# A change to a kernel

A Trainium2 kernel in Tile. Each change is traced through the code before it is run; then its result is given, and at the end why.

## The inputs

From the reference program:

~~~python
D_MODEL = 1024
BATCH = 1
SEQ = 256
DEPTH = 2
MLA_HEADS = 6
MLA_NOPE = 64
MLA_ROPE = 32
MLA_V = 64
MLA_Q_RANK = 256
MLA_KV_RANK = 128
ATTN_Q_BLOCK = 128
RET_HEADS = 5
RET_DK = 64
RET_DV = 64
RET_CHUNK = 128
MOBA_HEADS = 5
MOBA_DH = 64
MOBA_BLOCK = 256
MOBA_TOPK = 3
MOBA_Q_CHUNK = 64
ROPE_THETA = 10000.0
LN_EPS = 1e-5
RMS_EPS = 1e-6
D_FF = 2816
N_EXPERTS = 8
TOP_K = 2
D_FF_EXPERT = 3584
DN_ALPHA = (2 * DEPTH) ** 0.25
DN_BETA = (8 * DEPTH) ** -0.25
W_MLA_OUT = MLA_HEADS * MLA_V
W_RET_OUT = RET_HEADS * RET_DV
W_MOBA_OUT = MOBA_HEADS * MOBA_DH
MIX_WIDTH = W_MLA_OUT + W_RET_OUT + W_MOBA_OUT
IN_SIZES = (MLA_Q_RANK, MLA_KV_RANK, MLA_ROPE,
            RET_HEADS * RET_DK, RET_HEADS * RET_DK, RET_HEADS * RET_DV, RET_HEADS * RET_DV,
            MOBA_HEADS * MOBA_DH, MOBA_HEADS * MOBA_DH, MOBA_HEADS * MOBA_DH)
D_IN = sum(IN_SIZES)
N_DENSE = (DEPTH + 1) // 2
N_MOE = DEPTH // 2
kernel_name = "hymba_mla_retnet_moba_deepnorm_moe"
~~~

The reference program's inputs, by name, type and shape:

~~~text
x: float32 [1, 256, 1024]
ln_emb_g: float32 [1024]
ln_emb_b: float32 [1024]
w_in: float32 [2, 1024, 2656]
q_norm_g: float32 [2, 256]
kv_norm_g: float32 [2, 128]
w_uq: float32 [2, 256, 576]
w_ukv: float32 [2, 128, 768]
beta_mla: float32 [2, 384]
beta_moba: float32 [2, 320]
w_o: float32 [2, 1024, 1024]
ln1_g: float32 [2, 1024]
ln1_b: float32 [2, 1024]
ffn_w_gate: float32 [1, 1024, 2816]
ffn_w_up: float32 [1, 1024, 2816]
ffn_w_down: float32 [1, 2816, 1024]
router: float32 [1, 1024, 8]
exp_w_gate: float32 [1, 8, 1024, 3584]
exp_w_up: float32 [1, 8, 1024, 3584]
exp_w_down: float32 [1, 8, 3584, 1024]
ln2_g: float32 [2, 1024]
ln2_b: float32 [2, 1024]
~~~

## The kernel

This version passes the check below. Parts that the changes do not touch are left out, as marked.

~~~python
import math
from contextlib import ExitStack
import numpy as np
import concourse.bass as bass
import concourse.tile as tile
from concourse import mybir
# ... lines 7 to 12 stand in the diff
PS = bass.MemoryType.PSUM
P = 128
D = 1024
S = 256
KD = D // P
DEPTH = 2
HA, HB, HC = 6, 5, 5
NOPE, ROPE, DV = 64, 32, 64
D_FF = 2816
NE = 8
FE = 3584
ALPHA = (2 * DEPTH) ** 0.25
# ... lines 25 to 31 stand in the diff
GU_CH = D_FF // 256
FM = FE // 512
IN_A = 0
IN_QK = IN_A + 8 * W_A
# ... lines 36 to 43 left out
C_AL = C_MA + 256
C_DE = C_AL + HC * 256
C_CS = C_DE + HB * 256
C_CB = C_CS + 256
C_SB = C_CB + 2 * 64
C_CA = C_SB + 2 * 64
C_SA = C_CA + 2 * 32
C_ALL = C_SA + 2 * 32
M_ID = 0
M_IO = M_ID + 128
M_UT = M_IO + 128
M_ON = M_UT + 128
M_E8 = M_ON + 128
M_ALL = M_E8 + 8
V_LN = 0
V_Q = V_LN + 5 * 16
V_KV = V_Q + 2 * 2
V_BE = V_KV + 2
V_ALL = V_BE + 2 * 8
@with_exitstack
def trunk(ctx: ExitStack, tc: tile.TileContext, x, consts, mconsts, vecs, lnrows, w_in, w_uq, w_ukv, w_o,
          ffn_gu, ffn_dn, router, e_gate, e_up, e_down, out):
# ... lines 66 to 73 stand in the diff
        return pool.tile([P, 512], F32, tag="acc" if pool is acc else "wps", name=name)
    mc = cpool.tile([P, M_ALL], F32, name="mc")
    vec = cpool.tile([P, V_ALL], F32, name="vec")
# ... lines 77 to 87 stand in the diff
        nc.scalar.copy(hi[:, :n], src)
        (lo_eng or nc.vector).tensor_tensor(lo[:, :n], src, hi.bitcast(F32)[:, :n], ALU.subtract)
# ... lines 90 to 93 left out
        nc.tensor.matmul(o, alo, bhi, start=False, stop=stop)
    def transpose(o, src):
# ... lines 96 to 134 stand in the diff
        def proj_tok(off, n, post, kq=2, tt_outer=False, raw=None):
            raw = chunk(w_in[l, :, off:off + 8 * n], 8 * n) if raw is None else raw
            bs = [bank(acc, "pj") for _ in range(2)]
# ... lines 138 to 155 left out
        def proj_feat(off, nt, kq, post):
# ... lines 157 to 159 left out
            for k in range(8):
                if k % kq == 0:
                    hi, lo = split(raw[:, k * n:(k + kq) * n], kq * n)
                for t in range(nt):
# ... lines 164 to 168 left out
                    nc.tensor.matmul(o, lo[:, c], xhi[:, k, :], start=False, stop=(k == 7 and last))
            post(bs)
        cn = pool.tile([P, 2, 416], F32, tag="cn", name="cn")
        kp = pool.tile([P, 2, 128], F32, tag="kp", name="kp")
# ... lines 173 to 179 stand in the diff
            nc.vector.tensor_scalar(ms[:, 0:1], ss[:, 0:1], 1.0 / 256, RMS_EPS, ALU.mult, ALU.add)
            nc.vector.tensor_scalar(ms[:, 1:2], ss[:, 1:2], 1.0 / 128, RMS_EPS, ALU.mult, ALU.add)
            rs = small.tile([P, 2], F32, tag="rs2", name="rs2")
            rpow(rs, ms, 2)
            nc.vector.tensor_scalar_mul(cn[:, tt, 0:256], ps[:, 0:256], rs[:, 0:1])
# ... lines 185 to 204 stand in the diff
            for i, b in enumerate(bs):
                o = mqk[:, 2 * i:2 * i + 2, :].rearrange("p a b -> p (a b)")
                if i % 2:
                    nc.vector.tensor_copy(o, b)
                else:
                    nc.scalar.copy(o, b)
        def post_QK4(bs):
# ... lines 212 to 220 stand in the diff
        for k in range(2):
            for tt in range(2):
                transpose(b1[:, k * 256 + tt * P:k * 256 + (tt + 1) * P], cn[:, tt, k * P:(k + 1) * P])
# ... lines 224 to 226 left out
        for tt in range(2):
            transpose(b2[:, tt * P:(tt + 1) * P], cn[:, tt, 256:384])
        for tt in range(2):
            transpose(b2[:, 256 + tt * P:256 + (tt + 1) * P], kp[:, tt, :])
        nc.vector.tensor_scalar_mul(ckT, b2[:, 0:256], vec[:, V_KV + l:V_KV + l + 1])
        kT = pool.tile([P, HA, 256], F32, tag="kT", name="kT")
        nc.scalar.copy(kT[64:128, :, :], b2[64:128, 256:512].unsqueeze(1).to_broadcast([64, HA, 256]))
        qT = pool.tile([P, HA, 256], F32, tag="qT", name="qT")
# ... lines 235 to 246 left out
        va = pool.tile([P, 2, 384], F32, tag="va", name="va")
        for tt in range(2):
# ... lines 249 to 257 left out
        def softmax_head(h, qT_, kT_, vt, tab, scale, og):
# ... lines 259 to 261 left out
            sm = pool.tile([P, 384], F32, tag="sm", name="sm", bufs=2)
            pr = pool.tile([P, 384], F32, tag="pr", name="pr", bufs=2)
# ... lines 264 to 285 left out
            nc.vector.tensor_tensor(og[:, :, h, :], o, ri.unsqueeze(2).to_broadcast([P, 2, 64]), ALU.mult)
        mix = [cpool.tile([P, D], F32, tag="r", name="mix", bufs=2) for _ in range(2)]
        def rms_group(og, W, moff):
# ... lines 289 to 295 stand in the diff
                rs = small.tile([P, 1], F32, tag="rsg", name="rsg")
                rpow(rs, ms, 1)
                nc.vector.tensor_scalar_mul(mix[tt][:, moff:moff + W], ov, rs)
# ... lines 299 to 311 left out
        oa = pool.tile([P, 2, HA, 64], F32, tag="oa", name="oa")
# ... lines 313 to 315 left out
        rqk = pool.tile([P, 2, 640], F32, tag="uq", name="rqk")
# ... lines 317 to 320 left out
            t12 = pool.tile([P, 2, 5, 64], F32, tag="cn", name="rt", bufs=1)
# ... lines 322 to 335 left out
        rT = pool.tile([P, 5, 256], F32, tag="mqk", name="rT")
        rk4 = pool.tile([64, 256], F32, tag="mk4", name="rk4")
# ... lines 338 to 352 left out
        for h in range(HB):
# ... lines 354 to 357 left out
            nc.vector.tensor_tensor(pT[:, 0:256], b[:, 0:256], cst[:, C_DE + 256 * h:C_DE + 256 * (h + 1)], ALU.mult)
            nc.vector.tensor_tensor(pT[:, 256:384], b[:, 256:384], cst[:, C_DE + 256 * h:C_DE + 256 * h + P], ALU.mult)
            o = pv(b, pT, rv, h)
            nc.scalar.copy(ob_[:, :, h, :], o)
            for tt in range(2):
                st = small.tile([P, 6], F32, tag="gst", name="gst")
                nc.vector.bn_stats(st, ob_[:, tt, h, :])
                nc.vector.bn_aggr(gmv[:, tt, h, :], st)
        for tt in range(2):
            ve = small.tile([P, 5], F32, tag="gve", name="gve")
            nc.vector.tensor_scalar_add(ve, gmv[:, tt, :, 1], RMS_EPS)
            rs = small.tile([P, 5], F32, tag="grs", name="grs")
            rpow(rs, ve, 5)
            og = ob_[:, tt]
# ... lines 372 to 379 stand in the diff
                for j, k in enumerate(ks):
                    transpose(pt[:, j * P:(j + 1) * P], mix[tt][:, k * P:(k + 1) * P])
                for j, k in enumerate(ks):
                    be = vec[:, V_BE + 8 * l + k:V_BE + 8 * l + k + 1]
                    hv = mhi[:, k, qs[tt]]
                    nc.scalar.activation(hv, pt[:, j * P:(j + 1) * P], AF.Copy, scale=be)
                    nc.vector.scalar_tensor_tensor(mlo[:, k, qs[tt]], pt[:, j * P:(j + 1) * P], be,
# ... lines 387 to 393 stand in the diff
                    for k in ks:
                        cs = slice(n * 512, n * 512 + 512)
# ... lines 396 to 410 stand in the diff
                hts[x][j // 11] = pool.tile([P, 11, S], F32R, tag="h%s%d" % (("hi", "lo")[x], j // 11), name="ht")
            return hts[x][j // 11][:, j % 11, :]
        ob = [[bank(acc, "fo") for _ in range(2)] for _ in range(2)]
        def gu(c):
            raw = chunk(ffn_gu[c], 4096)
# ... lines 416 to 428 left out
                sg = pool.tile([P, 256], F32, tag="sg", name="sg", bufs=2)
                nc.scalar.activation(sg, bs[j][:, 0:256], AF.Silu)
                hh = pool.tile([P, 256], F32, tag="hh", name="hh", bufs=2)
# ... lines 432 to 435 left out
        def down(js):
            sp = {}
            for j in js:
                c = j // 4
                if c not in draw:
                    nj = min(4, 22 - 4 * c)
                    draw[c] = chunk(ffn_dn[:, 4096 * c:4096 * c + 1024 * nj], 1024 * nj)
                sp[j] = split(draw[c][:, (j % 4) * D:(j % 4 + 1) * D], D)
            for tt in range(2):
                t_ = slice(tt * P, (tt + 1) * P)
                for n in range(2):
                    for j in js:
                        cs = slice(n * 512, n * 512 + 512)
# ... lines 449 to 559 stand in the diff
            for tt in range(2):
                for j in range(2):
                    nc.vector.tensor_scalar(pm[:, tt, j * P:(j + 1) * P], iota, posm[:, tt, 2 * pr + j:2 * pr + j + 1],
                                            None, ALU.is_equal)
            pmf = pm.bitcast(F32)
            xgs = [[pool.tile([P, KD, P], F32R, tag=t, name=t, bufs=3) for t in ("xgh", "xgl")] for j in range(2)]
            for k2 in range(4):
                for hl, src in enumerate((xth, xtl)):
# ... lines 568 to 574 left out
                    for j in range(2):
                        o = xgs[j][hl][:, 2 * k2:2 * k2 + 2, :]
                        if j == 0:
# ... lines 578 to 583 stand in the diff
                b = bank(acc, "gsb")
                for tt in range(2):
                    nc.tensor.matmul(b[:, 256:264], pmf[:, tt, j * P:(j + 1) * P], gates[:, tt, :], start=(tt == 0), stop=False)
# ... lines 587 to 595 left out
        def gate_up(e, m, xg):
            xgh, xgl = xg[0], xg[1]
            bs = []
            for w in (e_gate, e_up):
                raw = mchunk(w[e, m])
                b = bank(wps, "eg")
                for k in range(KD):
                    if k % 2 == 0:
                        hi, lo = msplit(raw[:, k * 512:(k + 2) * 512])
# ... lines 605 to 625 stand in the diff
                    cs = slice(n * 512, n * 512 + 512)
                    mm3(yb[n], hth[:, j, :], htl[:, j, :], hi[:, cs], lo[:, cs], m == 0 and j == 0, m == FM - 1 and j == 3)
        def scatter(e, yb, xg):
# ... lines 629 to 635 stand in the diff
                ys_.append((yh, yl))
            for tt in range(2):
                for n in range(2):
                    b = bank(acc, "sc")
                    nc.tensor.matmul(b, pT[:, tt, :], ys_[n][0], start=True, stop=False)
# ... lines 641 to 646 stand in the diff
        for e in range(NE):
            for m in range(FM):
# ... lines 649 to 654 stand in the diff
                    if m == 0:
                        ys[e] = [bank(acc, "y") for _ in range(2)]
                    down(e, m, hh, ys[e])
# ... lines 658 to 664 stand in the diff
                nc.vector.tensor_copy(pc2, posm[:, :, bass.ds(e, 1)])
                gc2 = pool.tile([P, 2, 1], F32, tag="gc2", name="gc2")
                nc.vector.tensor_copy(gc2, gates[:, :, bass.ds(e, 1)])
# ... lines 668 to 680 left out
                xg2 = pool.tile([P, KD, P], F32, tag="xgh", name="xg2", bufs=3)
# ... lines 682 to 693 left out
                for m in range(FM):
                    bs = []
                    for w in (e_gate, e_up):
                        raw = raws.tile([P, 4096], F32, tag="raw", name="raw")
                        nc.sync.dma_start(raw, w[bass.ds(e, 1), m].rearrange("o p c -> (o p) c"))
                        b = bank(wps, "eg2")
# ... lines 700 to 713 stand in the diff
                    for j in range(4):
                        for n in range(2):
# ... lines 716 to 773 stand in the diff
    i = np.arange(P)[:, None].astype(np.float64)
    j = np.arange(256)[None, :].astype(np.float64)
    ok = j <= 128 + i
    c[:, C_MA:C_MA + 256] = np.where(ok, 0.0, NEG)
    for h in range(HC):
        sl = 2.0 ** (-8.0 * (h + 1.0) / HC)
        c[:, C_AL + 256 * h:C_AL + 256 * (h + 1)] = np.where(ok, -sl * 8.0 * (128 + i - j), NEG)
    for h in range(HB):
        lg = math.log(1.0 - 2.0 ** (-5.0 - h))
        c[:, C_DE + 256 * h:C_DE + 256 * (h + 1)] = np.where(j >= i, np.exp(lg * np.maximum(j - i, 0.0)) / 8.0, 0.0)
    def tabs(dim):
        pos = np.arange(S, dtype=f)
        inv = (f(10000.0) ** (-np.arange(0, dim, 2, dtype=f) / f(dim))).astype(f)
        ang = (pos[:, None] * inv[None, :]).astype(f)
        return np.cos(ang.astype(np.float64)).astype(f), np.sin(ang.astype(np.float64)).astype(f)
    ca, sa = tabs(ROPE)
    cb, sb = tabs(64)
    c[0:64, C_CS:C_CS + 256] = 1.0
    c[64:80, C_CS:C_CS + 256] = ca.T
    c[80:96, C_CS:C_CS + 256] = ca.T
    c[96:112, C_CS:C_CS + 256] = -sa.T
    c[112:128, C_CS:C_CS + 256] = sa.T
    for tt in range(2):
        t = slice(tt * P, (tt + 1) * P)
        c[:, C_CB + 64 * tt:C_CB + 64 * tt + 64] = np.concatenate([cb[t], cb[t]], 1)
        c[:, C_SB + 64 * tt:C_SB + 64 * tt + 64] = np.concatenate([-sb[t], sb[t]], 1)
        c[:, C_CA + 32 * tt:C_CA + 32 * tt + 32] = np.concatenate([ca[t], ca[t]], 1)
# ... lines 801 to 807 stand in the diff
    return c, m
def _kp(a):
    k = a.shape[0] // P
    return np.ascontiguousarray(a.reshape(k, P, a.shape[1]).transpose(1, 0, 2))
def _layout(i):
    x = i["x"][0]
    c, m = _constants()
    vecs = np.zeros((P, V_ALL), np.float32)
    lns = [(i["ln_emb_g"], i["ln_emb_b"])]
    for l in range(DEPTH):
        lns.append((i["ln1_g"][l], i["ln1_b"][l]))
        lns.append((i["ln2_g"][l], i["ln2_b"][l]))
    for n, (g, b) in enumerate(lns):
        vecs[:, V_LN + 16 * n:V_LN + 16 * n + 8] = g.reshape(8, P).T
# ... lines 822 to 832 left out
        rq, rk, rv, rg, mq, mk, mv = [w[:, o + 320 * t:o + 320 * (t + 1)] for t in range(7)]
        parts = [w[:, :416], np.concatenate([mq[:, :256], mk[:, :256]], 1),
                 np.concatenate([mq[:, 256:], mk[:, 256:]], 1), mv, rq, rk, rv, rg]
# ... lines 836 to 858 left out
    arrays, args = {}, []
# ... lines 860 to 868 left out
~~~

## The check

Each version is built for the chip and then run in the instruction-level simulator with its race detector on. The run must end, and the outputs must be finite and agree with the reference within bounds. A version can fail by a data race, a semaphore race, a deadlock, NaN or inf, wrong values, a read of memory that it has not written, or a refusal by the build. The simulator fills memory that was never written with NaN and refuses most reads of bytes that still belong to an earlier tile. Tile gives a tile its slot at its first write; tiles of one tag take their slots in the order in which the code first writes them, while other ready work may be reordered; a deadlock over slots is found when the kernel is built.

## Change 1, to the kernel above

~~~diff
--- before.py
+++ after.py
@@ -7,6 +7,7 @@
 from concourse._compat import with_exitstack
 F32 = mybir.dt.float32
 F32R = mybir.dt.float32r
+BF16 = mybir.dt.bfloat16
 AF = mybir.ActivationFunctionType
 ALU = mybir.AluOpType
 AX = mybir.AxisListType
@@ -25,7 +26,7 @@
 LN_EPS = 1e-5
 RMS_EPS = 1e-6
 NEG = -1.0e30
-RAW0, RAW2 = 4, 1
+RAW0, RAW2, SPL = 3, 2, 5
 POOL_LO = 8
 W_A = 416
 W_R = 320
@@ -66,8 +67,8 @@
     nc = tc.nc
     cpool = ctx.enter_context(tc.tile_pool(name="cpool", bufs=1))
     raws = ctx.enter_context(tc.tile_pool(name="raws", bufs=RAW0))
-    spl = ctx.enter_context(tc.tile_pool(name="spl", bufs=4))
-    small = ctx.enter_context(tc.tile_pool(name="small", bufs=4))
+    spl = ctx.enter_context(tc.tile_pool(name="spl", bufs=SPL))
+    small = ctx.enter_context(tc.tile_pool(name="small", bufs=3))
     acc = ctx.enter_context(tc.tile_pool(name="acc", bufs=4, space=PS))
     wps = ctx.enter_context(tc.tile_pool(name="wps", bufs=4, space=PS))
     def bank(pool, name):
@@ -77,11 +78,17 @@
     mhalf = cpool.tile([P, 8], F32, name="mhalf")
     nc.vector.memset(mhalf, -0.5)
     ident = mc[:, M_ID:M_ID + 128]
+    utb = cpool.tile([P, P], BF16, name="utb")
+    onb = cpool.tile([P, P], BF16, name="onb")
     def load(t, src):
         nc.sync.dma_start(t, src)
         return t
-    def chunk(src, n, pool=raws):
-        return load(pool.tile([P, 4096], F32, tag="raw", name="raw")[:, :n], src)
+    def chunk(src, n, pool=raws, parts=1):
+        t = pool.tile([P, 4096], F32, tag="raw", name="raw")
+        w = n // parts
+        for i in range(parts):
+            nc.sync.dma_start(t[:, i * w:(i + 1) * w], src[:, i * w:(i + 1) * w])
+        return t
     def split(src, n, lo_eng=None):
         hi = spl.tile([P, 1024], F32R, tag="whi", name="whi")
         lo = spl.tile([P, 1024], F32R, tag="wlo", name="wlo")
@@ -96,39 +103,38 @@
         nc.tensor.transpose(o, src, ident)
     def rpow(o, src, n):
         nc.gpsimd.tensor_tensor(o, src, mhalf[:, :n], ALU.pow)
-    def ln_stats(r):
-        st = small.tile([P, 2, 6], F32, tag="st", name="st")
-        for h in range(2):
-            nc.vector.bn_stats(st[:, h, :], r[:, h * 512:(h + 1) * 512])
-        mv = small.tile([P, 2], F32, tag="mv", name="mv")
-        nc.vector.bn_aggr(mv, st.rearrange("p a b -> p (a b)"))
-        ve = small.tile([P, 1], F32, tag="ve", name="ve")
-        nc.vector.tensor_scalar_add(ve, mv[:, 1:2], LN_EPS)
-        rs = small.tile([P, 1], F32, tag="rs", name="rs")
-        rpow(rs, ve, 1)
-        return mv, rs
     def ln_rows(pool, i, tags, bufs=1):
         return [load(pool.tile([P, D], F32, tag=t, name="gb", bufs=bufs), lnrows[2 * i + n:2 * i + n + 1, :].partition_broadcast(P))
                 for n, t in enumerate(tags)]
-    def gbv(i, k):
-        return vec[:, V_LN + 16 * i + k:V_LN + 16 * i + k + 1], vec[:, V_LN + 16 * i + 8 + k:V_LN + 16 * i + 9 + k]
-    def ln_to_T(xts, r, tt, i, xhi, xlo, xn):
-        mv, rs = ln_stats(r)
-        nc.vector.tensor_scalar(xn, r, mv[:, 0:1], rs[:, 0:1], ALU.subtract, ALU.mult)
+    def ln_sum(r, src, ps, sums):
+        for n in range(2):
+            cs = slice(n * 512, (n + 1) * 512)
+            nc.vector.scalar_tensor_tensor(r[:, cs], src[:, cs], ALPHA, ps[n], ALU.mult, ALU.add, accum_out=sums[:, n:n + 1])
+    def ln_core(r, sums, gb, t, o, jk):
+        g, b = gb
+        nm = small.tile([P, 1], F32, tag="nm", name="nm")
+        nc.vector.tensor_scalar(nm, sums[:, 0:1], sums[:, 1:2], -1.0 / D, ALU.add, ALU.mult)
+        ss = small.tile([P, 1], F32, tag="lss", name="lss")
+        nc.scalar.activation(jk, r, AF.Square, bias=nm, accum_out=ss)
+        nc.vector.scalar_tensor_tensor(t, r, nm, g, ALU.add, ALU.mult)
+        ve = small.tile([P, 1], F32, tag="ve", name="ve")
+        nc.gpsimd.tensor_scalar(ve, ss, 1.0 / D, LN_EPS, ALU.mult, ALU.add)
+        rs = small.tile([P, 1], F32, tag="rs", name="rs")
+        rpow(rs, ve, 1)
+        for n in range(2):
+            cs = slice(n * 512, (n + 1) * 512)
+            nc.vector.scalar_tensor_tensor(o[:, cs], t[:, cs], rs, b[:, cs], ALU.mult, ALU.add)
+    def to_T(src, tt, xhi, xlo):
+        t_ = slice(tt * P, (tt + 1) * P)
         for q in range(2):
             pt = bank(wps, "pt")
             for j in range(4):
-                transpose(pt[:, j * P:(j + 1) * P], xn[:, (4 * q + j) * P:(4 * q + j + 1) * P])
-            xt = xts[:, q, :]
+                transpose(pt[:, j * P:(j + 1) * P], src[:, (4 * q + j) * P:(4 * q + j + 1) * P])
             ks = slice(4 * q, 4 * q + 4)
-            t_ = slice(tt * P, (tt + 1) * P)
-            for j in range(4):
-                g, b = gbv(i, 4 * q + j)
-                nc.scalar.activation(xhi[:, 4 * q + j, t_], pt[:, j * P:(j + 1) * P], AF.Identity, bias=b, scale=g)
-                nc.vector.tensor_scalar(xt[:, j * P:(j + 1) * P], pt[:, j * P:(j + 1) * P], g, b, ALU.mult, ALU.add)
-            nc.vector.tensor_tensor(xlo[:, ks, t_], xt.rearrange("p (a b) -> p a b", b=P), xhi.bitcast(F32)[:, ks, t_],
-                                    ALU.subtract)
-    def mixer(l, pool, cst, xhi, xlo, xres, finish):
+            pv_ = pt.rearrange("p (a b) -> p a b", b=P)
+            nc.scalar.copy(xhi[:, ks, t_], pv_)
+            nc.vector.tensor_tensor(xlo[:, ks, t_], pv_, xhi.bitcast(F32)[:, ks, t_], ALU.subtract)
+    def mixer(l, pool, cst, xhi, xlo, xres, raw):
         qs = [slice(tt * P, (tt + 1) * P) for tt in range(2)]
         def kx(k, tt):
             return xhi[:, k, qs[tt]], xlo[:, k, qs[tt]]
@@ -173,7 +179,7 @@
         nc.gpsimd.memset(kp, 0.0)
         def post_A(tt, ps):
             ss = small.tile([P, 2], F32, tag="ss", name="ss")
-            jk = pool.tile([P, 384], F32, tag="jk", name="jk", bufs=1)
+            jk = pool.tile([P, D], BF16, tag="oa", name="jk")
             nc.scalar.activation(jk[:, 0:256], ps[:, 0:256], AF.Square, accum_out=ss[:, 0:1])
             nc.scalar.activation(jk[:, 256:384], ps[:, 256:384], AF.Square, accum_out=ss[:, 1:2])
             ms = small.tile([P, 2], F32, tag="ms", name="ms")
@@ -185,20 +191,14 @@
             nc.vector.tensor_scalar_mul(cn[:, tt, 256:384], ps[:, 256:384], rs[:, 1:2])
             ca = cst[:, C_CA + 32 * tt:C_CA + 32 * tt + 32]
             sa = cst[:, C_SA + 32 * tt:C_SA + 32 * tt + 32]
-            t1 = small.tile([P, 32], F32, tag="kr1", name="kr1")
-            t2 = small.tile([P, 32], F32, tag="kr2", name="kr2")
+            t1 = small.tile([P, 32], F32, tag="kr1", name="kr1", bufs=2)
+            t2 = small.tile([P, 32], F32, tag="kr2", name="kr2", bufs=2)
             nc.vector.tensor_tensor(t1, ps[:, 384:416], ca, ALU.mult)
             nc.vector.tensor_tensor(t2[:, 0:16], ps[:, 400:416], sa[:, 0:16], ALU.mult)
             nc.vector.tensor_tensor(t2[:, 16:32], ps[:, 384:400], sa[:, 16:32], ALU.mult)
             nc.gpsimd.tensor_tensor(kp[:, tt, 64:96], t1, t2, ALU.add)
             nc.gpsimd.tensor_tensor(kp[:, tt, 96:128], t1, t2, ALU.add)
-        raw = chunk(w_in[l, :, IN_A:IN_A + 8 * W_A], 8 * W_A)
-        if l == 0:
-            load(cst, consts)
         proj_tok(IN_A, W_A, post_A, tt_outer=True, raw=raw)
-        uq = load(pool.tile([P, 2, HA, 128], F32, tag="uq", name="uq"), w_uq[l])
-        ukv = load(pool.tile([P, 768], F32, tag="ukv", name="ukv"), w_ukv[l])
-        finish()
         mqk = pool.tile([P, 5, 256], F32, tag="mqk", name="mqk")
         mk4 = pool.tile([64, 256], F32, tag="mk4", name="mk4")
         def post_QK(bs):
@@ -212,9 +212,13 @@
             nc.vector.tensor_copy(mqk[0:64, 4, :], bs[0][0:64, 0:256])
             nc.scalar.copy(mk4, bs[0][64:128, 0:256])
         proj_feat(IN_QK, 4, 2, post_QK)
+        if l == 0:
+            load(cst, consts)
         proj_feat(IN_QK4, 1, 8, post_QK4)
         mv = pool.tile([P, 2, W_R], F32, tag="mv_", name="mv_")
         proj_tok(IN_MV, W_R, lambda tt, ps: nc.scalar.copy(mv[:, tt, :], ps[:, :W_R]), kq=3)
+        uq = load(pool.tile([P, 2, HA, 128], F32, tag="uq", name="uq"), w_uq[l])
+        ukv = load(pool.tile([P, 768], F32, tag="ukv", name="ukv"), w_ukv[l])
         cqT = pool.tile([P, 2, 256], F32, tag="cqT", name="cqT")
         ckT = pool.tile([P, 256], F32, tag="ckT", name="ckT")
         b1 = bank(wps, "b1")
@@ -289,7 +293,7 @@
             for tt in range(2):
                 ov = og[:, tt].rearrange("p h d -> p (h d)")
                 ss = small.tile([P, 1], F32, tag="ssg", name="ssg")
-                jk = pool.tile([P, 384], F32, tag="jk", name="jk", bufs=1)
+                jk = pool.tile([P, 384], F32, tag="sm", name="jk", bufs=2)
                 nc.scalar.activation(jk[:, :W], ov, AF.Square, accum_out=ss)
                 ms = small.tile([P, 1], F32, tag="msg", name="msg")
                 nc.vector.tensor_scalar(ms, ss, 1.0 / W, RMS_EPS, ALU.mult, ALU.add)
@@ -372,8 +376,8 @@
             for h in range(HB):
                 nc.vector.tensor_scalar(og[:, h, :], og[:, h, :], gmv[:, tt, h, 0:1], rs[:, h:h + 1], ALU.subtract, ALU.mult)
             nc.vector.tensor_tensor(mix[tt][:, 704:1024], og.rearrange("p h d -> p (h d)"), rg[:, tt, :], ALU.mult)
-        mhi = mixer.pre.tile([P, KD, S], F32R, tag="xhi", name="mhi")
-        mlo = mixer.pre.tile([P, KD, S], F32R, tag="xlo", name="mlo")
+        mhi = pool.tile([P, KD, S], F32R, tag="qT", name="mhi")
+        mlo = pool.tile([P, KD, S], F32R, tag="kT", name="mlo")
         for ks in ((0, 1, 2), (3, 4), (5, 6, 7)):
             for tt in range(2):
                 pt = bank(wps, "mt")
@@ -387,7 +391,7 @@
                                                    hv.bitcast(F32), ALU.mult, ALU.subtract)
         ob = [[bank(acc, "wo") for _ in range(2)] for _ in range(2)]
         raw = [chunk(w_o[l, :, 4096 * c:4096 * (c + 1)], 4096) for c in range(2)]
-        for ks in ((0,), (1,), (2,), (3,), (4, 5, 6, 7)):
+        for ks in ((0,), (1,), (2,), (3,), (4,), (5, 6, 7)):
             sp = {k: split(raw[k // 4][:, (k % 4) * D:(k % 4 + 1) * D], D) for k in ks}
             for tt in range(2):
                 for n in range(2):
@@ -396,15 +400,14 @@
                         mm3(ob[tt][n], mhi[:, k, qs[tt]], mlo[:, k, qs[tt]], sp[k][0][:, cs], sp[k][1][:, cs], k == 0, k == 7)
         return residual(ob, xres)
     def residual(ob, xres):
-        rs = []
+        o = []
         for tt in range(2):
             r = cpool.tile([P, D], F32, tag="r", name="r", bufs=2)
-            for n in range(2):
-                cs = slice(n * 512, (n + 1) * 512)
-                nc.vector.scalar_tensor_tensor(r[:, cs], xres[:, tt, cs], ALPHA, ob[tt][n], ALU.mult, ALU.add)
-            rs.append(r)
-        return rs
-    def ffn(pool, xhi, xlo, xres, finish):
+            sums = small.tile([P, 2], F32, tag="sums", name="sums")
+            ln_sum(r, xres[tt], ob[tt], sums)
+            o.append((r, sums))
+        return o
+    def ffn(pool, xhi, xlo, xres):
         hts = [[None, None] for _ in range(2)]
         def hh_t(x, j):
             if hts[x][j // 11] is None:
@@ -449,111 +452,99 @@
                         mm3(ob[tt][n], hh_t(0, j)[:, t_], hh_t(1, j)[:, t_], sp[j][0][:, cs], sp[j][1][:, cs], j == 0, j == 21)
         for c in range(GU_CH):
             gu(c)
-            if c == 0:
-                finish()
             if c >= 2 and c % 2 == 0:
                 for j in range(4 * (c // 2 - 1), 4 * (c // 2)):
                     if j < 18:
                         down([j])
-        down([18, 19, 20, 21])
+        down([18])
+        down([19, 20, 21])
         return residual(ob, xres)
-    def moe(pool, raws2, rin, ln_i):
-        g_, b_ = ln_rows(pool, ln_i, ("xgh", "xgl"), 3)
+    def moe(pool, pool2, raws2, rin, gb):
         rw = load(pool.tile([P, KD, NE], F32, tag="rw", name="rw"), router)
-        xth = pool.tile([P, 2, D], F32R, tag="xth", name="xth")
-        xtl = pool.tile([P, 2, D], F32R, tag="xtl", name="xtl")
-        lg = pool.tile([P, 2, NE], F32, tag="lg", name="lg")
+        xth = pool2.tile([P, 2, D], F32R, tag="xth", name="xth")
+        xtl = pool2.tile([P, 2, D], F32R, tag="xtl", name="xtl")
         ya = []
         nchunk = [0]
-        def mchunk(src):
+        def mchunk(src, parts=1):
             i_ = nchunk[0] % (RAW0 + RAW2)
             nchunk[0] += 1
-            return chunk(src, 4096, raws if i_ < RAW0 else raws2)
+            return chunk(src, 4096, raws if i_ < RAW0 else raws2, parts)
+        def sm8(name, n=NE, dt=F32):
+            return pool.tile([P, 2, n], dt, tag=name, name=name)
+        s0, s1, sel, posm, gates = sm8("s0"), sm8("s1"), sm8("sel", NE, BF16), sm8("posm"), sm8("gates")
+        v0, v1 = sm8("v0", 1), sm8("v1", 1)
+        e8 = mc[:, M_E8:M_E8 + 8]
         x1s = []
+        pc = bank(acc, "pc")
         for tt in range(2):
-            mv, rs = ln_stats(rin[tt])
-            x1 = pool.tile([P, D], F32, tag="x1", name="x1", bufs=2)
-            nc.vector.tensor_scalar(x1, rin[tt], mv[:, 0:1], rs[:, 0:1], ALU.subtract, ALU.mult)
-            pl = bank(acc, "lgp")
+            r, sums = rin[tt]
+            x1 = pool2.tile([P, D], F32, tag="x1", name="x1", bufs=2)
+            jk = pool2.tile([P, D], BF16, tag="hh", name="jk", bufs=2)
+            ln_core(r, sums, gb, x1, x1, jk)
+            x1s.append(x1)
+            nc.scalar.copy(xth[:, tt, :], x1)
+            lt = bank(acc, "lgp")
             for q in range(2):
                 pt = bank(wps, "pt")
                 for j in range(4):
                     transpose(pt[:, j * P:(j + 1) * P], x1[:, (4 * q + j) * P:(4 * q + j + 1) * P])
-                xt = pool.tile([P, 512], F32, tag="sg", name="xtm", bufs=2)
+                xt = pool2.tile([P, 512], F32, tag="sg", name="xtm", bufs=2)
+                if q == 0:
+                    nc.scalar.copy(xt, pt)
+                else:
+                    nc.vector.tensor_copy(xt, pt)
                 for j in range(4):
                     k = 4 * q + j
-                    g, b = gbv(ln_i, k)
-                    o, s_ = xt[:, j * P:(j + 1) * P], pt[:, j * P:(j + 1) * P]
-                    if j % 2 == 0:
-                        nc.scalar.activation(o, s_, AF.Identity, bias=b, scale=g)
-                    else:
-                        nc.vector.tensor_scalar(o, s_, g, b, ALU.mult, ALU.add)
-                for j in range(4):
-                    k = 4 * q + j
-                    nc.tensor.matmul(pl[:, 0:NE], xt[:, j * P:(j + 1) * P], rw[:, k, :], start=(k == 0), stop=(k == 7))
-            nc.vector.tensor_copy(lg[:, tt, :], pl[:, 0:NE])
-            x1s.append(x1)
-        def token_major(tt):
-            x1 = x1s[tt]
-            eng = nc.gpsimd if tt == 0 else nc.vector
-            eng.tensor_tensor(x1, x1, g_, ALU.mult)
-            eng.tensor_tensor(x1, x1, b_, ALU.add)
-            nc.scalar.copy(xth[:, tt, :], x1)
+                    nc.tensor.matmul(lt[0:NE, 0:P], rw[:, k, :], xt[:, j * P:(j + 1) * P], start=(k == 0), stop=(k == 7))
+            lts = pool.tile([NE, P], F32, tag="lts", name="lts", bufs=2)
+            nc.vector.tensor_copy(lts, lt[0:NE, 0:P])
+            lp = bank(acc, "lp")
+            nc.tensor.matmul(lp[:, 0:NE], lts, ident[0:NE, 0:NE], start=True, stop=True)
+            lg = pool.tile([P, NE], F32, tag="lg", name="lg", bufs=2)
+            nc.vector.tensor_copy(lg, lp[:, 0:NE])
+            def top(src, v, nm):
+                nc.vector.tensor_reduce(v[:, tt], src, AX.X, ALU.max)
+                eq = pool.tile([P, NE], F32, tag=nm + "e", name="eq", bufs=2)
+                nc.vector.scalar_tensor_tensor(eq, src, v[:, tt], e8, ALU.is_equal, ALU.mult)
+                m = pool.tile([P, 1], F32, tag=nm + "m", name="m", bufs=2)
+                nc.vector.tensor_reduce(m, eq, AX.X, ALU.max)
+                return eq, m
+            eq, m = top(lg, v0, "a")
+            nc.vector.tensor_scalar(s0[:, tt], eq, m, None, ALU.is_equal)
+            l2 = pool.tile([P, NE], F32, tag="l2", name="l2", bufs=2)
+            nc.vector.scalar_tensor_tensor(l2, s0[:, tt], -3.0e38, lg, ALU.mult, ALU.add)
+            eq, m = top(l2, v1, "b")
+            nc.vector.scalar_tensor_tensor(sel[:, tt], eq, m, s0[:, tt], ALU.is_equal, ALU.add)
+            nc.vector.tensor_scalar(s1[:, tt], eq, m, None, ALU.is_equal)
             nc.vector.tensor_tensor(xtl[:, tt, :], x1, xth[:, tt, :].bitcast(F32), ALU.subtract)
-            y = cpool.tile([P, D], F32, tag="r", name="ya", bufs=2)
-            nc.scalar.activation(y, x1, AF.Copy, scale=ALPHA)
-            ya.append(y)
-        def t28(name, n=NE):
-            return pool.tile([P, 2, n], F32, tag=name, name=name)
-        e8 = mc[:, M_E8:M_E8 + 8].unsqueeze(1).to_broadcast([P, 2, NE])
-        def top(src, nm):
-            v = t28(nm + "v", 1)
-            nc.vector.tensor_reduce(v, src, AX.X, ALU.max)
-            eq = t28(nm + "q")
-            nc.vector.tensor_tensor(eq, src, v.to_broadcast([P, 2, NE]), ALU.is_equal)
-            nc.vector.tensor_tensor(eq, eq, e8, ALU.mult)
-            m = t28(nm + "m", 1)
-            nc.vector.tensor_reduce(m, eq, AX.X, ALU.max)
-            sel = t28(nm + "s")
-            nc.vector.tensor_tensor(sel, eq, m.to_broadcast([P, 2, NE]), ALU.is_equal)
-            return v, sel
-        v0, s0 = top(lg, "a")
-        l2 = t28("l2")
-        nc.vector.scalar_tensor_tensor(l2, s0, -3.0e38, lg, ALU.mult, ALU.add)
-        v1, s1 = top(l2, "b")
-        dv = t28("dv", 1)
-        nc.vector.tensor_tensor(dv, v1, v0, ALU.subtract)
-        ex = t28("ex", 1)
-        nc.scalar.activation(ex, dv, AF.Exp)
-        w0 = t28("w0", 1)
-        nc.vector.tensor_scalar_add(w0, ex, 1.0)
-        nc.vector.reciprocal(w0, w0)
-        w1 = t28("w1", 1)
-        nc.vector.tensor_tensor(w1, ex, w0, ALU.mult)
-        gates = t28("gates")
-        gt = t28("gt")
-        nc.vector.tensor_tensor(gates, s0, w0.to_broadcast([P, 2, NE]), ALU.mult)
-        nc.vector.tensor_tensor(gt, s1, w1.to_broadcast([P, 2, NE]), ALU.mult)
-        nc.vector.tensor_tensor(gates, gates, gt, ALU.add)
-        sel = t28("sel")
-        nc.vector.tensor_tensor(sel, s0, s1, ALU.add)
-        pc = bank(acc, "pc")
-        ut, on = mc[:, M_UT:M_UT + 128], mc[:, M_ON:M_ON + 128]
-        nc.tensor.matmul(pc[:, 0:8], ut, sel[:, 0, :], start=True, stop=False)
-        nc.tensor.matmul(pc[:, 8:16], on, sel[:, 0, :], start=False, stop=False)
-        nc.tensor.matmul(pc[:, 8:16], ut, sel[:, 1, :], start=False, stop=False)
-        nc.tensor.matmul(pc[:, 16:24], on, sel[:, 0, :], start=False, stop=False)
-        nc.tensor.matmul(pc[:, 16:24], on, sel[:, 1, :], start=False, stop=True)
-        off = t28("off")
-        nc.vector.tensor_scalar(off, sel, -1000.0, 1000.0, ALU.mult, ALU.add)
-        posm = t28("posm")
-        nc.vector.tensor_tensor(posm, off, pc[:, 0:16].rearrange("p (a b) -> p a b", b=8), ALU.add)
-        cmax = pool.tile([P, 1], F32, tag="cmax", name="cmax")
-        nc.vector.tensor_reduce(cmax, pc[:, 16:24], AX.X, ALU.max)
-        cint = pool.tile([P, 1], mybir.dt.int32, tag="cint", name="cint")
-        nc.vector.tensor_copy(cint, cmax)
-        for tt in range(2):
-            token_major(tt)
+            if tt == 0:
+                nc.tensor.matmul(pc[:, 0:8], utb, sel[:, 0], start=True, stop=False)
+                nc.tensor.matmul(pc[:, 8:16], onb, sel[:, 0], start=False, stop=False)
+                nc.tensor.matmul(pc[:, 16:24], onb, sel[:, 0], start=False, stop=False)
+            else:
+                nc.tensor.matmul(pc[:, 8:16], utb, sel[:, 1], start=False, stop=False)
+                nc.tensor.matmul(pc[:, 16:24], onb, sel[:, 1], start=False, stop=True)
+        nc.vector.scalar_tensor_tensor(posm, sel, -1000.0, pc[:, 0:16].rearrange("p (a b) -> p a b", b=8), ALU.mult, ALU.add)
+        def rest():
+            dv, ex, w0, w1, gt = sm8("dv", 1), sm8("ex", 1), sm8("w0", 1), sm8("w1", 1), sm8("gt")
+            nc.vector.tensor_tensor(dv, v1, v0, ALU.subtract)
+            nc.scalar.activation(ex, dv, AF.Exp)
+            nc.vector.tensor_scalar_add(w0, ex, 1.0)
+            nc.vector.reciprocal(w0, w0)
+            nc.vector.tensor_tensor(w1, ex, w0, ALU.mult)
+            nc.vector.tensor_tensor(gates, s0, w0.to_broadcast([P, 2, NE]), ALU.mult)
+            nc.vector.tensor_tensor(gt, s1, w1.to_broadcast([P, 2, NE]), ALU.mult)
+            nc.vector.tensor_tensor(gates, gates, gt, ALU.add)
+            cmax = pool.tile([P, 1], F32, tag="cmax", name="cmax")
+            nc.vector.tensor_reduce(cmax, pc[:, 16:24], AX.X, ALU.max)
+            cint = pool.tile([P, 1], mybir.dt.int32, tag="cint", name="cint")
+            nc.vector.tensor_copy(cint, cmax)
+            for tt in range(2):
+                y = cpool.tile([P, D], F32, tag="r", name="ya", bufs=2)
+                nc.scalar.activation(y, x1s[tt], AF.Copy, scale=ALPHA)
+                ya.append(y)
+            return cint
+        cints = []
         iota = mc[:, M_IO:M_IO + 128]
         def gather(pr):
             pm = pool.tile([P, 2, 256], F32R, tag="pm", name="pm", bufs=2)
@@ -578,6 +569,8 @@
                             nc.vector.tensor_copy(o, bv[:, :, 0:P])
                         else:
                             nc.scalar.copy(o, bv[:, :, P:256])
+            if pr == 0:
+                cints.append(rest())
             gs = pool.tile([P, 2], F32, tag="gs", name="gs", bufs=2)
             pT = pool.tile([P, 2, 2, P], F32R, tag="pTm", name="pTm", bufs=2)
             for j in range(2):
@@ -605,21 +598,21 @@
                     cs = slice((k % 2) * 512, (k % 2 + 1) * 512)
                     mm3(b, xgh[:, k, :], xgl[:, k, :], hi[:, cs], lo[:, cs], k == 0, k == 7)
                 bs.append(b)
-            sg = pool.tile([P, 512], F32, tag="sg", name="sg", bufs=2)
+            sg = pool2.tile([P, 512], F32, tag="sg", name="sg", bufs=2)
             nc.scalar.activation(sg, bs[0], AF.Silu)
-            hh = pool.tile([P, 512], F32, tag="hh", name="hh", bufs=2)
+            hh = pool2.tile([P, 512], F32, tag="hh", name="hh", bufs=2)
             nc.vector.tensor_tensor(hh, bs[1], sg, ALU.mult)
             return hh
         def down(e, m, hh, yb):
             b = bank(acc, "ht")
             for j in range(4):
                 transpose(b[:, j * P:(j + 1) * P], hh[:, j * P:(j + 1) * P])
-            hth = pool.tile([P, 4, P], F32R, tag="hth", name="hth", bufs=2)
-            htl = pool.tile([P, 4, P], F32R, tag="htl", name="htl", bufs=2)
+            ht = pool2.tile([P, 2, 4, P], F32R, tag="ht", name="ht", bufs=2)
+            hth, htl = ht[:, 0], ht[:, 1]
             bv = b.rearrange("p (a b) -> p a b", b=P)
             nc.scalar.copy(hth, bv)
             nc.vector.tensor_tensor(htl, bv, hth.bitcast(F32), ALU.subtract)
-            raw = mchunk(e_down[e, m])
+            raw = mchunk(e_down[e, m], 4 if e == NE - 1 and m == FM - 1 else 1)
             for j in range(4):
                 hi, lo = msplit(raw[:, j * D:(j + 1) * D])
                 for n in range(2):
@@ -629,7 +622,7 @@
             gs, pT = xg[2], xg[3]
             ys_ = []
             for n in range(2):
-                yt = pool.tile([P, 2, 512], F32R, tag="x1", name="yt", bufs=2)
+                yt = pool2.tile([P, 2, 512], F32R, tag="x1", name="yt", bufs=2)
                 yh, yl = yt[:, 0, :], yt[:, 1, :]
                 nc.scalar.activation(yh, yb[n], AF.Copy, scale=gs)
                 nc.vector.scalar_tensor_tensor(yl, yb[n], gs, yh.bitcast(F32), ALU.mult, ALU.subtract)
@@ -641,6 +634,14 @@
                     nc.tensor.matmul(b, pT[:, tt, :], ys_[n][1], start=False, stop=True)
                     cs = slice(n * 512, (n + 1) * 512)
                     nc.vector.tensor_tensor(ya[tt][:, cs], ya[tt][:, cs], b, ALU.add)
+        def ln_rows_bc2():
+            o = []
+            for n, t in enumerate(("xgh", "xgl")):
+                row = load(pool2.tile([1, D], F32, tag="x1", name="row", bufs=2), lnrows[8 + n:9 + n, :])
+                g = pool.tile([P, D], F32, tag=t, name="gb", bufs=3)
+                nc.gpsimd.partition_broadcast(g, row)
+                o.append(g)
+            return o
         pend = None
         xgs = {0: gather(0)}
         ys = {}
@@ -649,6 +650,8 @@
                 hh = gate_up(e, m, xgs[e // 2][e % 2])
                 if pend is not None:
                     pend()
+                if m == 3 and e == NE - 1:
+                    gb = ln_rows_bc2()
                 if m == 3 and e % 2 == 1 and e < NE - 1:
                     xgs[e // 2 + 1] = gather(e // 2 + 1)
                 def pend(e=e, m=m, hh=hh):
@@ -658,7 +661,7 @@
                     if m == FM - 1:
                         scatter(e, ys[e], xgs[e // 2][e % 2])
         pend()
-        cnt = nc.values_load(cint[0:1, 0:1], min_val=0, max_val=S)
+        cnt = nc.values_load(cints[0][0:1, 0:1], min_val=0, max_val=S)
         with tc.If(cnt > P):
             with tc.For_i(0, NE) as e:
                 pc2 = pool.tile([P, 2, 1], F32, tag="pc2", name="pc2")
@@ -700,14 +703,14 @@
                         for k in range(KD):
                             nc.tensor.matmul(b, xg2[:, k, :], raw[:, k * 512:(k + 1) * 512], start=(k == 0), stop=(k == 7))
                         bs.append(b)
-                    sg = pool.tile([P, 512], F32, tag="sg", name="sg2", bufs=2)
+                    sg = pool2.tile([P, 512], F32, tag="sg", name="sg2", bufs=2)
                     nc.scalar.activation(sg, bs[0], AF.Silu)
-                    hh = pool.tile([P, 512], F32, tag="hh", name="hh2", bufs=2)
+                    hh = pool2.tile([P, 512], F32, tag="hh", name="hh2", bufs=2)
                     nc.vector.tensor_tensor(hh, bs[1], sg, ALU.mult)
                     b = bank(wps, "ht2")
                     for j in range(4):
                         transpose(b[:, j * P:(j + 1) * P], hh[:, j * P:(j + 1) * P])
-                    ht = pool.tile([P, 4, P], F32, tag="hth", name="ht2", bufs=2)
+                    ht = pool2.tile([P, 4, P], F32, tag="ht", name="ht2", bufs=2)
                     nc.vector.tensor_copy(ht.rearrange("p a b -> p (a b)"), b)
                     raw = raws.tile([P, 4096], F32, tag="raw", name="raw")
                     nc.sync.dma_start(raw, e_down[bass.ds(e, 1), m].rearrange("o p c -> (o p) c"))
@@ -716,58 +719,84 @@
                             nc.tensor.matmul(y2[n], ht[:, j, :], raw[:, j * D + n * 512:j * D + n * 512 + 512],
                                              start=(m == 0 and j == 0), stop=(m == FM - 1 and j == 3))
                 for n in range(2):
-                    yf = pool.tile([P, 512], F32, tag="x1", name="yf2", bufs=2)
+                    yf = pool2.tile([P, 512], F32, tag="x1", name="yf2", bufs=2)
                     nc.vector.tensor_scalar_mul(yf, y2[n], gs[:, 0:1])
                     for tt in range(2):
                         b = bank(wps, "sc2")
                         nc.tensor.matmul(b, pT[:, tt, :], yf, start=True, stop=True)
                         cs = slice(n * 512, (n + 1) * 512)
                         nc.vector.tensor_tensor(ya[tt][:, cs], ya[tt][:, cs], b, ALU.add)
-        return ya
-    r = [load(cpool.tile([P, D], F32, tag="r", name="r", bufs=2), x[tt * P:(tt + 1) * P, :]) for tt in range(2)]
-    load(mc, mconsts)
-    load(vec, vecs)
+        return ya, gb
+    xin = [cpool.tile([P, D], F32, tag="r", name="r", bufs=2) for _ in range(2)]
+    load(xin[0], x[0:P, :])
+    load(ident, mconsts[:, M_ID:M_ID + 128])
+    load(xin[1], x[P:S, :])
     with tc.tile_pool(name="pre", bufs=1) as pre:
         cst = pre.tile([P, C_ALL], F32, name="cst")
-        mixer.pre = pre
-        def enter(i, xns, gb, xts):
-            xhi = pre.tile([P, KD, S], F32R, tag="xhi", name="xhi")
-            xlo = pre.tile([P, KD, S], F32R, tag="xlo", name="xlo")
-            xres = pre.tile([P, 2, D], F32, tag="xres", name="xres")
-            for tt in range(2):
-                ln_to_T(xts[tt], r[tt], tt, i, xhi, xlo, xns[tt])
-            def finish():
-                g, b = gb()
-                for tt in range(2):
-                    nc.gpsimd.tensor_tensor(xns[tt], xns[tt], g, ALU.mult)
-                    nc.gpsimd.tensor_tensor(xres[:, tt, :], xns[tt], b, ALU.add)
-            return xhi, xlo, xres, finish
+        gb = None
+        r = None
+        def win_a(l):
+            return chunk(w_in[l, :, IN_A:IN_A + 8 * W_A], 8 * W_A, parts=4)
+        xr_ = [pre.tile([P, D], F32, tag="xr%d" % tt, name="xr") for tt in range(2)]
+        def x3(dt, name):
+            return pre.tile([P, KD, S], dt, tag="x3", name=name, bufs=3)
+        def enter(pool, r, gb, xr_=None):
+            xhi, xlo = x3(F32R, "xhi"), x3(F32R, "xlo")
+            xres = []
+            for tt in range(2):
+                xr = xr_[tt] if xr_ else pre.tile([P, D], F32, tag="xr%d" % tt, name="xr")
+                jk = pool.tile([P, D], BF16, tag="oa", name="jk")
+                ln_core(r[tt][0], r[tt][1], gb, xr, xr, jk)
+                to_T(xr, tt, xhi, xlo)
+                xres.append(xr)
+            return xhi, xlo, xres
+        def gb_load(i):
+            t = x3(F32, "gb").rearrange("p a b -> p (a b)")
+            return [load(t[:, n * D:(n + 1) * D], lnrows[2 * i + n:2 * i + n + 1, :].partition_broadcast(P)) for n in range(2)]
         for l in range(DEPTH):
             with tc.tile_pool(name="mix%d" % l, bufs=1) as mp:
-                args = enter(2 * l, [mp.tile([P, D], F32, tag=t, name="xn") for t in ("uq", "kT")],
-                             lambda: ln_rows(mp, 2 * l, ("qT", "va")),
-                             [mp.tile([P, 2, 512], F32, tag=t, name="xt") for t in ("mqk", "cn")])
-                r = mixer(l, mp, cst, *args)
+                if l == 0:
+                    t = x3(F32, "gb").rearrange("p a b -> p (a b)")
+                    gb = [t[:, 0:D], t[:, D:2 * D]]
+                    for n in range(2):
+                        row = load(mp.tile([1, D], F32, tag=("uq", "mqk")[n], name="row"), lnrows[n:n + 1, :])
+                        nc.gpsimd.partition_broadcast(gb[n], row)
+                    raw = win_a(0)
+                    load(vec, vecs)
+                    load(mc[:, M_IO:], mconsts[:, M_IO:])
+                    nc.gpsimd.tensor_copy(utb, mc[:, M_UT:M_UT + 128])
+                    nc.gpsimd.tensor_copy(onb, mc[:, M_ON:M_ON + 128])
+                    r = []
+                    for tt in range(2):
+                        sums = small.tile([P, 2], F32, tag="sums", name="sums")
+                        nc.vector.tensor_reduce(sums, xin[tt].rearrange("p (a b) -> p a b", b=512), AX.X, ALU.add)
+                        r.append((xin[tt], sums))
+                    xx = enter(mp, r, gb, xr_)
+                else:
+                    raw = win_a(l)
+                    xx = enter(mp, r, gb)
+                r = mixer(l, mp, cst, *xx, raw)
+                if l == 0:
+                    gb = gb_load(1)
             if l == 0:
                 with tc.tile_pool(name="ffn", bufs=1) as fp:
-                    xn = fp.tile([P, 2, D], F32, tag="hhi1", name="xn")
-                    gb = fp.tile([P, 2, D], F32, tag="hlo1", name="gb")
-                    xt = fp.tile([P, 2, 2, 512], F32, tag="xt", name="xt")
-                    args = enter(1, [xn[:, tt, :] for tt in range(2)],
-                                 lambda: [load(gb[:, n, :], lnrows[2 + n:3 + n, :].partition_broadcast(P)) for n in range(2)],
-                                 [xt[:, tt] for tt in range(2)])
-                    r = ffn(fp, *args)
-    with tc.tile_pool(name="moe", bufs=1) as mp:
-        with tc.tile_pool(name="raws2", bufs=RAW2) as raws2:
-            ya = moe(mp, raws2, r, 3)
-        gb = ln_rows(mp, 4, ("xgh", "xgl"), 3)
+                    xx = enter(fp, r, gb)
+                    r = ffn(fp, *xx)
+                    gb = gb_load(2)
+    with tc.tile_pool(name="moe", bufs=1) as mp, tc.tile_pool(name="moe2", bufs=1) as mp2, \
+            tc.tile_pool(name="raws2", bufs=RAW2) as raws2:
+        gb = ln_rows(mp2, 3, ("ht", "ht"), 2)
+        ya, gb = moe(mp, mp2, raws2, r, gb)
         for tt in range(2):
-            mv, rs = ln_stats(ya[tt])
-            xn = mp.tile([P, D], F32, tag="x1", name="xo", bufs=2)
-            nc.vector.tensor_scalar(xn, ya[tt], mv[:, 0:1], rs[:, 0:1], ALU.subtract, ALU.mult)
-            nc.vector.tensor_tensor(xn, xn, gb[0], ALU.mult)
-            nc.vector.tensor_tensor(xn, xn, gb[1], ALU.add)
-            nc.sync.dma_start(out[0, tt * P:(tt + 1) * P, :], xn)
+            sums = small.tile([P, 2], F32, tag="sums", name="sums")
+            nc.vector.tensor_reduce(sums, ya[tt].rearrange("p (a b) -> p a b", b=512), AX.X, ALU.add)
+            t = mp.tile([P, D], F32, tag="xgh", name="t", bufs=3)
+            jk = mp2.tile([P, D], BF16, tag="hh", name="jk", bufs=2)
+            xo = mp.tile([P, D], F32, tag="xgl", name="xo", bufs=3)
+            ln_core(ya[tt], sums, gb, t, xo, jk)
+            for n in range(2):
+                cs = slice(n * 512, (n + 1) * 512)
+                nc.sync.dma_start(out[0, tt * P:(tt + 1) * P, cs], xo[:, cs])
 def _constants():
     f = np.float32
     c = np.zeros((P, C_ALL), f)
@@ -801,7 +830,7 @@
         c[:, C_SA + 32 * tt:C_SA + 32 * tt + 32] = np.concatenate([-sa[t], sa[t]], 1)
     m = np.zeros((P, M_ALL), f)
     m[:, M_ID:M_ID + 128] = np.eye(P, dtype=f)
-    m[:, M_IO:M_IO + 128] = np.arange(128, dtype=f)[None, :]
+    m[:, M_IO:M_IO + 128] = np.arange(128, dtype=f)[None, :] - 1000.0
     m[:, M_UT:M_UT + 128] = np.triu(np.ones((P, P), f), 1)
     m[:, M_ON:M_ON + 128] = 1.0
     m[:, M_E8:M_E8 + 8] = 8.0 - np.arange(8, dtype=f)[None, :]
~~~

### Trace

1. Inventory, in the diff's order.
- Constants: `RAW0, RAW2, SPL = 3, 2, 5`; `small` goes from 4 to 3 bufs; `BF16` is defined.
- New cpool tiles `utb`, `onb`. `chunk` may load in `parts` and returns the full tile.
- `ln_stats`, `gbv`, `ln_to_T` are removed; `ln_sum`, `ln_core`, `to_T` are added.
- Mixer: `jk` moves to tags "oa" and "sm"; `kr1`, `kr2` get 2 bufs; `raw` is passed in; `load(cst, consts)`, `uq` and `ukv` loads move later; `mhi`, `mlo` take tags "qT", "kT".
- `residual` returns (r, sums); the last split groups are regrouped in w_o and the ffn.
- MoE: per-tt router, `pc` accumulated over the tt loop, `rest()` deferred into gather 0, pools split into `pool` and `pool2`, "hth"/"htl" merged into "ht", `ln_rows_bc2` added.
- Top level: `x3` tag with 3 bufs, `xr0`/`xr1`, partition broadcasts, split loads of `mc`, new tail. `iota` is lowered by 1000.

2. Raw chunks. `win_a` loads 8 * 416 = 3328 columns in 4 parts of 832, which covers 0 to 3327. The expert chunk of 4096 in 4 parts gives 1024 each. The printed users slice explicitly (`raw[:, k * n:(k + kq) * n]`, `draw[c][:, (j % 4) * D:...]`), so the wider return value alters nothing there. The users inside `proj_tok` are left out.

3. `ln_core` arithmetic. `nm = (sums0 + sums1) * -1/1024` is minus the mean. Square with `bias=nm` and `accum_out=ss` sums (r - mean)^2. `t = (r + nm) * g`, then `o = t * rs + b`. With `ve = ss/1024 + 1e-5` and power -0.5 from `mhalf`, this is the layer norm. `pow` on GpSimd keeps its earlier form. The GpSimd operands `ss` and `ve` are SBUF.

4. Constants ahead of first use. Does `ident` exist before `to_T`? `load(ident, mconsts[:, M_ID:M_ID + 128])` comes before `enter`. `utb` and `onb` are copied from `mc` after `load(mc[:, M_IO:], mconsts[:, M_IO:])`. `vec` is loaded before the mixer, where V_Q, V_KV and V_BE are read. The l = 0 `gb` halves are written by `partition_broadcast` from rows loaded just before.

5. `cst`: who writes it first? It is allocated by `cst = pre.tile([P, C_ALL], F32, name="cst")`, with no load beside it. The only load in the printed code is now
`proj_feat(IN_QK, 4, 2, post_QK)` / `if l == 0:` / `load(cst, consts)`.
Before it stands `proj_tok(IN_A, W_A, post_A, tt_outer=True, raw=raw)`. The callback `post_A` holds `ca = cst[:, C_CA + 32 * tt:C_CA + 32 * tt + 32]` and `nc.vector.tensor_tensor(t1, ps[:, 384:416], ca, ALU.mult)`, then two multiplies by `sa`. The removed lines had `load(cst, consts)` directly ahead of that same `proj_tok`.

6. Run by hand, l = 0. `raw = win_a(0)`, then `enter`, then `mixer(0, ...)`. `proj_tok` is called with `post_A`. For tt = 0, `t1` reads cst columns C_CA to C_CA+31 and `t2` reads C_SA columns; for tt = 1, the next 32 of each. No instruction has yet been recorded that writes any byte of `cst`. Only then are `proj_feat` and the load recorded.

7. Could automatic dependencies save it? Dependencies follow the order in which the code issues accesses: a read recorded before the write has no producer to wait on, and the later DMA gets a write-after-read edge behind it. The load is therefore pushed after the multiply, rather than before it. A tile also gets its slot only at its first write, so at that read `cst` has no written bytes at all. Could `post_A` be deferred past the load? The body of `proj_tok` is partly left out, but its banks `bs` are local, the twin `proj_feat` ends with `post(bs)`, and nothing after the call takes a result to finish later. Nothing printed writes those bytes in l = 0 under another name either: pool "pre" is opened fresh and `cst` has its own tag.

8. Layer 1 would find `cst` loaded, and the attention tables C_MA, C_AL and C_DE in layer 0 are used after the new load. The fault is confined to the `kp` rotary columns of layer 0, yet these are unconditional and feed `kT`.

9. `x3` with 3 slots. l = 0: gb, xhi, xlo fill all three. `gb_load(1)` takes the slot of the first gb, whose last reader is `ln_core` in `enter`. The ffn's xhi and xlo take the mixer's slots, whose projections are finished. Nothing in a slot's release depends on a later tile of the tag.

10. `mhi`/`mlo` on "qT"/"kT": 8 * 256 * 4 = 8192 bytes against the old 6 * 256 * 4 = 6144. The growth is 4 KiB in total, while xhi, xlo and the separate gb tags shrink elsewhere. The full SBUF total cannot be formed from the printed lines.

11. Router shapes. `lt[0:NE, 0:P]` = rw (128x8) transposed times xt (128x128), giving 8x128. `lp` = lts (8x128) transposed times an 8x8 identity, giving 128x8. `pc` takes start=True once, on columns 0:8; the Trainium skill's page on PSUM says that clears the bits of the whole bank on the written quadrants, so 8:16 and 16:24 overwrite first and add at tt = 1. `lt` and `lp` are other banks. First writes run lt0, lp0, pc, lt1, lp1; the fifth can use lt0's slot, free after `lts`. The matmul operands utb, onb and sel are all bf16 with 0 or 1 values, exact.

12. Positions. A selected token has pos - 1000 and meets iota = j - 1000 at j = pos. An unselected token has pos >= 0 against at most -873, so it never matches. For the branch, an offset of 128 leaves -128 or more, still no match. The exact lines there are left out.

13. MoE tags. "xgh" has 3 slots: at e = 7, m = 3 the tiles of e = 5 and e = 6 are dead, leaving room for `gb`. The "ht" slots hold the gb rows only until both `ln_core` calls, ahead of the first `down`. `rest` reads `pc`, v0, v1, s0, s1 and the x1 tiles, all written before gather 0 ends.

14. Weighing. The read of `cst` in `post_A` for layer 0 occurs on every schedule, at the first projection. The bytes have no writer at that point. Whether the tool reports it as an unallocated tile or as NaN from unwritten bytes, the nature is a read of never-written memory. The forecast is a failure of that kind; NaN in outputs is the next likely label.

Verdict before the run: it reads memory that it has not written, or goes out of bounds (chance of passing: 4 in 100).

### Result

The version read memory that it had not written, or went out of bounds.

~~~text
RuntimeError: Attempt to read data for sbuf tensor cst_87 (id: 13) accessed memory that's uninitialized
~~~

## Trying a fix

Steps 5 to 7 found this fault. The message's `cst_87` is the tile `cst`, read in `post_A` at `C_CA` and `C_SA` before `load(cst, consts)` is issued. Those 128 columns must load ahead of the first `proj_tok`; the columns below `C_CA` can keep the change's later load.

~~~diff
--- before.py
+++ after.py
@@ -199,4 +199,6 @@
             nc.gpsimd.tensor_tensor(kp[:, tt, 64:96], t1, t2, ALU.add)
             nc.gpsimd.tensor_tensor(kp[:, tt, 96:128], t1, t2, ALU.add)
+        if l == 0:
+            load(cst[:, C_CA:], consts[:, C_CA:])
         proj_tok(IN_A, W_A, post_A, tt_outer=True, raw=raw)
         mqk = pool.tile([P, 5, 256], F32, tag="mqk", name="mqk")
@@ -214,5 +216,5 @@
         proj_feat(IN_QK, 4, 2, post_QK)
         if l == 0:
-            load(cst, consts)
+            load(cst[:, :C_CA], consts[:, :C_CA])
         proj_feat(IN_QK4, 1, 8, post_QK4)
         mv = pool.tile([P, 2, W_R], F32, tag="mv_", name="mv_")
~~~

The two loads cover columns 0 to `C_CA` and `C_CA` to `C_ALL` without overlap, so every column has one writer, and the rotary reads of `post_A` follow theirs. `post_QK` reads nothing of `cst`. No tile is added and no space total moves. The remaining risk is a second fault hidden by the early stop, in the reused tags or the reworked router, where some lines are left out. A pass is likely. Chance of passing: 83 in 100.

The patched version passed the check.

The run confirms that the patched version passes the whole check in the simulator; it was not run on a chip. The patch cures the fault: the two rotary tables get a writer traced ahead of `post_A`. It gives up the late load for those 128 columns only, and costs one more DMA. The run does not test the two loads apart. The printed lines show no other early reader of `cst`.

## Why change 1 failed

The deciding rule comes from the order of the traced accesses, and the message and the passing run bear it out: a value must have a write traced ahead of its read, because Tile makes a read wait only for writes already in the access history. Before the change, `load(cst, consts)` stood directly ahead of the `proj_tok` call and gave these reads their producer.

On a chip, nothing would put the table in SBUF before the multiply, so `kp` would be built from leftover bytes. That is harm, though not run.

The trace in hindsight. The forecast was right. Steps 5 to 7 decided it.

Step 10 is false where it says "xhi, xlo and the separate gb tags shrink elsewhere". In pool "pre", the old `xhi`, `xlo` and `xres` took 3 * 8192 = 24576 bytes per partition. The new "x3" tag takes 3 * 8192 and `xr0`, `xr1` take 2 * 4096, in total 32768, which is growth of 8192.

Step 7 rested partly on the left-out body of `proj_tok`; the message fits its reading that `post_A` is not deferred past the load. Step 12 left the branch's lines open. In the simulator the failing run settled nothing later than the read. The trace named no second fault, and the pass of the patched version shows none that this check finds.

To carry over. When a change delays the load of a shared constant table, list every slice of that table read by any instruction traced between the old and the new place of the load, those in callbacks included; under Tile a read traced before the write is not made to wait for it.
